# A change to a kernel

A Trainium2 kernel in raw Bass. Each change is traced through the code before it is run; then its result is given, and at the end why.

## The inputs

From the reference program:

~~~python
D_MODEL = 1024
BATCH = 1
SEQ = 4096
DEPTH = 1
DEC_BATCH = 1
DEC_SEQ = 2048
PAST_LEN = 128
HEAD_DIM = 64
N_ATTN_HEADS = 12
D_ATTN = N_ATTN_HEADS * HEAD_DIM
N_FOURIER_GROUPS = 4
FOURIER_GROUP = 64
D_FOURIER = N_FOURIER_GROUPS * FOURIER_GROUP
D_MIX = D_ATTN + D_FOURIER
D_IN_PROJ = 4 * D_ATTN + 2 * D_FOURIER
PATTERNS = ((128, 1), (512, 4), (2048, 16))
BLOCK = 64
N_BUCKETS = 32
MAX_DISTANCE = 1024
RMS_EPS = 1e-6
NEG = -1e30
kernel_name = "hybrid_dilated_attn_fnet_encoder"
_drawn_inputs = setup_inputs
def setup_inputs(seed: int = 0) -> dict:
    key = jax.random.key(seed)
    ks = jax.random.split(key, 10)
    f32 = jnp.float32
    x_prompt = jax.random.normal(ks[0], (BATCH, SEQ, D_MODEL), f32)
    x_sample = jax.random.normal(ks[1], (DEC_BATCH, DEC_SEQ, D_MODEL), f32)
    norm_g = 1.0 + 0.01 * jax.random.normal(ks[2], (DEPTH, D_MODEL), f32)
    w_in = jax.random.normal(ks[3], (DEPTH, D_MODEL, D_IN_PROJ), f32) * D_MODEL ** -0.5
    q_norm_g = 1.0 + 0.01 * jax.random.normal(ks[4], (DEPTH, HEAD_DIM), f32)
    k_norm_g = 1.0 + 0.01 * jax.random.normal(ks[5], (DEPTH, HEAD_DIM), f32)
    rel_bias = 0.1 * jax.random.normal(ks[6], (N_BUCKETS, N_ATTN_HEADS), f32)
    w_four = jax.random.normal(ks[7], (DEPTH, N_FOURIER_GROUPS, FOURIER_GROUP, FOURIER_GROUP), f32) * FOURIER_GROUP ** -0.5
    w_out = jax.random.normal(ks[8], (DEPTH, D_MIX, D_MODEL), f32) * D_MIX ** -0.5
    return {"x_prompt": x_prompt, "x_sample": x_sample, "norm_g": norm_g, "w_in": w_in,
            "q_norm_g": q_norm_g, "k_norm_g": k_norm_g, "rel_bias": rel_bias,
            "w_four": w_four, "w_out": w_out}
def setup_inputs(seed=0):
    import zlib
    import numpy as np
    out = dict(_drawn_inputs(seed))
    spreads = {}
    factors = {'norm_g': 8.0, 'q_norm_g': 8.0, 'k_norm_g': 8.0, 'rel_bias': 8.0}
    for name, (base, spread) in spreads.items():
        noise = np.random.default_rng([zlib.crc32(name.encode()), seed]).standard_normal(out[name].shape)
        drawn = base * np.exp(spread * noise) if base else spread * noise
        out[name] = __import__('jax').numpy.asarray(drawn.astype(out[name].dtype))
    for name, factor in factors.items():
        out[name] = (out[name] * factor).astype(out[name].dtype)
    return out
~~~

## The kernel

This version passes the check below. Parts that the changes do not touch are left out, as marked.

~~~python
import math
from contextlib import ExitStack
import numpy as np
import concourse.bass as bass
from concourse import mybir
from concourse.alu_op_type import AluOpType as ALU
F32 = mybir.dt.float32
F32R = mybir.dt.float32r
ACT = mybir.ActivationFunctionType
AX = mybir.AxisListType
P = 128
D = 1024
HD = 64
NH = 12
DA = NH * HD
NG = 4
DF = NG * HD
SEQS = (4096, 2048)
BASES = (0, 4096)
TOKENS = sum(SEQS)
TILES = TOKENS // P
KC = D // P
HALF = 2 * DA + DF
BANK = 512
BUCKETS = 32
MAX_DISTANCE = 1024
EPS = 1e-6
NEG = -1e30
DILS = (1, 4, 16)
TURN, SCORE, EXP, TURN_P = 5, 4, 2, 1
REACH = 64
LINE = 384
VW = HD + 1
VROW = (NH + 1) * VW
# ... lines 35 to 40 stand in the diff
    n = np.abs(rel)
    nf = np.maximum(n, 1).astype(np.float32)
    large = exact + (np.log(nf / np.float32(exact)) / np.float32(math.log(MAX_DISTANCE / exact))
                     * np.float32(half - exact)).astype(np.int32)
    return np.where(rel > 0, half, 0) + np.where(n < exact, n, np.minimum(large, half - 1))
def constants():
    rel = np.arange(LINE) - (LINE // 2 - 1)
    onehot = np.zeros((BUCKETS + 1, len(DILS) * LINE), np.float32)
    for i, dil in enumerate(DILS):
        for j, r in enumerate(rel):
            row = t5_bucket(np.asarray(r * dil)) if abs(r) <= REACH else BUCKETS
            onehot[row, i * LINE + j] = 1.0 if abs(r) <= REACH else NEG
    a = 2 * np.pi * np.outer(np.arange(HD), np.arange(HD)) / HD
# ... lines 54 to 56 left out
    for name, s in zip("ab", SEQS):
        n1 = s // N2
        a = 2 * np.pi * np.outer(np.arange(n1), np.arange(n1)) / n1
        c, sn = np.cos(a), np.sin(a)
        out["c_first_" + name] = np.block([[c, -sn], [-sn, -c]])
        n, k1, k2 = np.arange(N2)[:, None, None], np.arange(n1)[None, :, None], np.arange(N2)[None, None, :]
        a = 2 * np.pi * ((n * (k1 + n1 * k2)) % s) / s
        second = np.concatenate([np.cos(a), np.sin(a)], axis=0) / math.sqrt(s * HD)
        out["c_second_" + name] = second.reshape(2 * N2, n1 * N2)
    return {k: np.ascontiguousarray(v, np.float32) for k, v in out.items()}
class Core:
    def __init__(self, nc, io):
        self.nc, self.io, self.keep = nc, io, ExitStack()
    def sb(self, stack, name, shape, dt=F32):
        return stack.enter_context(self.nc.sbuf_tensor(name, shape, dt))
    def ps(self, stack, name):
        return stack.enter_context(self.nc.psum_tensor(name, [P, BANK], F32))
    def sem(self, name):
        return self.keep.enter_context(self.nc.semaphore(name))
def build(nc, io):
    core = Core(nc, io)
    with core.keep:
        core.ident = core.sb(core.keep, "ident", [P, P])
        core.rstd_x = core.sb(core.keep, "rstd_x", [P, TILES])
        scratch = {"q": [TOKENS, DA], "k": [TOKENS, DA], "v": [TOKENS, VROW], "gate": [TOKENS, D],
                   "ab": [TOKENS, 2 * DF], "four": [TOKENS, DF], "line": [len(DILS), NH, P, LINE],
# ... lines 83 to 94 stand in the diff
        combine(core)
def setup(core):
    nc, io, dram = core.nc, core.io, core.dram
    loaded, cleared, mm_done = (core.sem("setup_" + n) for n in ("loaded", "cleared", "mm_done"))
    with ExitStack() as st:
        onehot = core.sb(st, "onehot", [BUCKETS + 1, len(DILS) * LINE])
        rel = core.sb(st, "rel", [BUCKETS + 1, NH])
        line = core.line
# ... lines 103 to 109 left out
        def _(pool):
            pool.memset(wf[:], 0.0).then_inc(cleared, 1)
            pool.memset(rel[:], 1.0).then_inc(cleared, 1)
        @block.sync
        def _(sp):
            sp.dma_start(core.ident[:], io["c_ident"]).then_inc(loaded, 16)
            sp.dma_start(onehot[:], io["c_onehot"]).then_inc(loaded, 16)
            sp.dma_start(chan[:], io["c_chan"]).then_inc(loaded, 16)
            sp.wait_ge(cleared, 2)
            sp.dma_start(rel[0:BUCKETS, :], io["rel_bias"]).then_inc(loaded, 16)
            for g in range(NG):
                lo = HD * (g % 2)
                sp.dma_start(wf[lo:lo + HD, g // 2, lo:lo + HD], io["w_four"][g]).then_inc(loaded, 16)
        @block.tensor
        def _(pe):
            pe.wait_ge(loaded, 16 * n_loads)
# ... lines 126 to 128 left out
            for gp in range(2):
                for ab in range(2):
                    pe.matmul(ps_chan[gp][:, ab * P:(ab + 1) * P], chan[:, ab * P:(ab + 1) * P], wf[:, gp, :],
                              start=True, stop=True).then_inc(mm_done, 1)
        @block.vector
        def _(dve):
# ... lines 135 to 139 left out
def project(core, half):
    nc, io, dram = core.nc, core.io, core.dram
    name = lambda n: f"p{half}_{n}"
    S = lambda n: core.sem(name(n))
    STAGES, PARTS = 6, 4
    w_in, w_hi_done, w_lo_done = [S(f"w_in{i}") for i in range(STAGES)], S("w_hi_done"), S("w_lo_done")
    gain_in, x_in, ones_done = S("gain_in"), [S("x_in0"), S("x_in1")], S("ones_done")
    sq_done, root_done, mean_done, h_done = S("sq_done"), S("root_done"), S("mean_done"), S("h_done")
    t_done, hi_done, lo_done = S("t_done"), S("hi_done"), S("lo_done")
    mm_done = [S(f"mm_done{c}") for c in range(4)]
    out_done = [S(f"out_done{c}") for c in range(4)]
# ... lines 151 to 153 left out
    stored = [S("stored0"), S("stored1")]
# ... lines 155 to 157 left out
    source = [half * 2 * DA + c * BANK for c in range(3)] + [4 * DA + half * DF]
    in_part = KC // PARTS
    units = [(c, slice(k, k + in_part)) for c in order for k in range(0, KC, in_part)]
    first = lambda t: isinstance(t, int) and t == 0
# ... lines 162 to 178 left out
    with ExitStack() as st:
        sb = lambda n, shape, dt=F32: core.sb(st, name(n), shape, dt)
        w_hi, w_lo = sb("w_hi", [P, KC, HALF], F32R), sb("w_lo", [P, KC, HALF], F32R)
        stage = [sb(f"stage{i}", [P, in_part, BANK]) for i in range(STAGES)]
        gain = sb("gain", [P, KC])
        x = [sb(f"x{i}", [P, D]) for i in range(2)]
        h = [sb(f"h{i}", [P, D]) for i in range(2)]
        h_hi = [sb(f"h_hi{i}", [P, KC, P], F32R) for i in range(2)]
        h_lo = [sb(f"h_lo{i}", [P, KC, P], F32R) for i in range(2)]
        if half == 0:
            squares_x, sumsq_x = sb("squares_x", [P, D]), sb("sumsq_x", [P, 1])
            squares = sb("squares", [P, BANK])
            sumsq, mean, root, inv, work, rstd = (sb(n, [P, 8]) for n in
                                                  ("sumsq", "mean", "root", "inv", "work", "rstd"))
            rows = [sb(f"qk{i}", [P, 2 * DA]) for i in range(2)]
            ab = [sb(f"ab{i}", [P, 2 * DF]) for i in range(2)]
            u, ut = sb("u", [P, DF]), sb("ut", [P, 2 * P])
        else:
            rows = [sb(f"v{i}", [P, VROW]) for i in range(2)]
            gate = [sb(f"gate{i}", [P, D]) for i in range(2)]
            expo, denom = sb("expo", [P, BANK]), sb("denom", [P, BANK])
# ... lines 200 to 203 left out
        def _(pool):
            if half == 1:
                for i in range(2):
                    pool.memset(rows[i][:], 1.0).then_inc(ones_done, 1)
        @block.sync
        def _(sp):
            def load_x(t, s):
                if not early(t):
                    sp.wait_ge(h_done, t - 1)
                sp.dma_start(x[s][:], io["x"][bass.ds(t * P, P), :]).then_inc(x_in[s], 16)
            load_x(0, 0)
            with nc.allow_non_contiguous_dma(reason="a gain per channel, 4 KiB in all"):
                sp.dma_start(gain[:], io["norm_g"].rearrange("(k p) -> p k", p=P)).then_inc(gain_in, 16)
            w_rows = io["w_in"].rearrange("(k p) n -> p k n", p=P)
            for n, (c, ks) in enumerate(units):
                if n >= STAGES:
                    sp.wait_ge(w_lo_done, n - STAGES + 1)
                sp.dma_start(stage[n % STAGES][:, :, 0:width[c]],
# ... lines 222 to 228 stand in the diff
            def step(t, s):
                if not late(t):
                    load_x(t + 2, s)
                for c in range(4):
                    sp.wait_ge(out_done[c], t + 1)
                to = bass.ds(t * P, P)
                if half == 0:
                    sp.dma_start(dram["q"][to, :], rows[s][:, 0:DA]).then_inc(stored[s], 16)
                    sp.dma_start(dram["k"][to, :], rows[s][:, DA:2 * DA]).then_inc(stored[s], 16)
                    sp.dma_start(dram["ab"][to, :], ab[s][:]).then_inc(stored[s], 16)
                else:
                    sp.dma_start(dram["v"][to, :], rows[s][:]).then_inc(stored[s], 16)
                    sp.dma_start(dram["gate"][to, :], gate[s][:]).then_inc(stored[s], 16)
            tiles(sp, step)
            for s in range(2):
                sp.wait_ge(stored[s], 16 * n_stores * (TILES // 2))
            if half == 0:
                sp.wait_ge(lines_out, 16 * len(DILS))
        @block.tensor
        def _(pe):
# ... lines 249 to 257 left out
            def product(t, s, c):
                if not first(t):
                    pe.wait_ge(out_done[c], t)
                cols = slice(c * BANK, c * BANK + width[c])
                for k in range(KC):
                    if first(t) and k % in_part == 0:
                        pe.wait_ge(w_lo_done, PARTS * order.index(c) + k // in_part + 1)
                    for n, (a, b) in enumerate(((h_hi, w_hi), (h_hi, w_lo), (h_lo, w_hi))):
                        ins = pe.matmul(ps[c][:, 0:width[c]], a[s][:, k, :], b[:, k, cols],
                                        start=(k == 0 and n == 0), stop=(k == KC - 1 and n == 2))
                ins.then_inc(mm_done[c], 1)
            def turn_u(t):
                pe.wait_ge(u_done, t + 1)
                for j in range(2):
                    ins = pe.transpose(ps[3][:, DF + j * P:DF + (j + 1) * P], u[:, j * P:(j + 1) * P], core.ident[:])
                ins.then_inc(ut_done, 1)
            def channel_dft(t):
                pe.wait_ge(ut_copied, t + 1)
                to = ps[3][:].rearrange("p (ab j c) -> p ab j c", ab=2, j=2)
                for j in range(2):
                    ins = pe.matmul(to[:, :, j, :], ut[:, j * P:(j + 1) * P],
                                    core.chan_w[:, j, :].rearrange("p (ab c) -> p ab c", ab=2),
# ... lines 280 to 294 left out
        def _(act):
# ... lines 296 to 314 left out
            def values(t, s, c):
                if c == 0 and not early(t):
                    act.wait_ge(stored[s], slot_stores(t, s))
                n = 8 if c == 0 else 4
                act.activation(rows[s][:, 0:NH * VW].rearrange("p (h w) -> p h w", w=VW)[:, 8 * c:8 * c + n, 0:HD],
                               ps[c][:, 0:n * HD].rearrange("p (h w) -> p h w", w=HD),
                               ACT.Copy).then_inc(out_done[0] if c == 0 else v_tail_done, 1)
            def gate_exp(t, c):
                lo = 4 * HD if c == 1 else 0
# ... lines 324 to 343 left out
            def split_w(n):
                c, ks = units[n]
                act.wait_ge(w_in[n % STAGES], 16 * (n // STAGES + 1))
                act.activation(w_hi[:, ks, c * BANK:c * BANK + width[c]], stage[n % STAGES][:, :, 0:width[c]],
                               ACT.Copy).then_inc(w_hi_done, 1)
            act.wait_ge(gain_in, 16)
# ... lines 350 to 360 left out
        def _(dve):
# ... lines 362 to 394 left out
            def slot_free(t, s):
                if not early(t):
                    dve.wait_ge(stored[s], slot_stores(t, s))
            def head_norm(t, s, c, links):
# ... lines 399 to 402 left out
                dve.tensor_scalar(mean[:], sumsq[:], 1.0 / HD, EPS, ALU.mult, ALU.add).then_inc(mean_done, 1)
# ... lines 404 to 410 left out
            def silu(t, s, c, n):
                lo = 4 * HD if c == 1 else 0
                w = slice(lo, width[c])
                at = {3: DA, 1: 0, 2: 4 * HD}[c]
# ... lines 415 to 423 left out
                dve.tensor_tensor(gate[s][:, at:at + width[c] - lo], ps[c][:, w], denom[:, w],
                                  ALU.mult).then_inc(out_done[c], 1)
            def step(t, s):
                links = t * TILE_LINKS + 2 * X_LINKS - (X_LINKS if last(t) else 0)
                if half == 0:
                    dve.wait_ge(mm_done[3], t + 1)
                    dve.tensor_copy(u[:], ps[3][:, 0:DF]).then_inc(u_done, 1)
                if not last(t):
                    split(t + 1, 1 - s)
                if half == 0:
                    for c in range(3):
# ... lines 435 to 438 left out
                        if c == 0:
                            dve.wait_ge(ut_done, t + 1)
                            dve.tensor_copy(ut[:], ps[3][:, DF:2 * DF]).then_inc(ut_copied, 1)
                        if c == 1:
                            dve.wait_ge(ab_done, t + 1)
                            dve.tensor_copy(ab[s][:], ps[3][:]).then_inc(out_done[3], 1)
                else:
                    for n, c in enumerate((3, 1, 2)):
# ... lines 447 to 449 left out
            def split_w(n):
                c, ks = units[n]
                cols = slice(c * BANK, c * BANK + width[c])
                dve.wait_ge(w_hi_done, n + 1)
                dve.tensor_tensor(w_lo[:, ks, cols], stage[n % STAGES][:, :, 0:width[c]], w_hi[:, ks, cols].bitcast(F32),
# ... lines 455 to 458 left out
                if n == PARTS:
                    norm_x(1, 1, X_LINKS)
                split_w(n)
            tiles(dve, step)
class Piece:
    def __init__(self, name, seq, base, level, i):
        self.name, self.seq, self.base, self.level, self.i = name, seq, base, level, i
# ... lines 466 to 515 stand in the diff
                    have = have.rearrange("p (k c) -> p k c", c=DF)
                sp.dma_start(to, have).then_inc(stored[m % OUT], 16)
            def spectrum_stored(name):
# ... lines 519 to 530 stand in the diff
            for m, at in enumerate(pieces):
                store(m)
                while ready < len(pieces) and ready - IN <= m:
                    new = pieces[ready]
                    if new.level == 2:
                        last_g = max(i for i, x in enumerate(pieces) if x.level == 1 and x.name == new.name)
                        if m < last_g + (1 if new.name == "a" else 0):
                            break
                        if new.i == 0:
# ... lines 540 to 550 stand in the diff
                if at.level == 2:
                    pe.wait_ge(fine_in, 32)
                for j in range(BANKS):
                    if m >= 1:
                        pe.wait_ge(out_done[j % 2], BANKS // 2 * (m - 1) + j // 2 + 1)
                    if at.level == 1:
                        ins = pe.matmul(ps[j][0:at.out_rows, :], first[at.name][:], have[:, j * BANK:(j + 1) * BANK],
                                        start=True, stop=True)
                    else:
                        for i in range(2 * j, 2 * j + 2):
                            k1 = at.i * k1s + i
                            ins = pe.matmul(ps[j][0:N2, i % 2 * DF:(i % 2 + 1) * DF],
                                            second[at.name][:, k1 * N2:(k1 + 1) * N2],
                                            have[:, i * DF:(i + 1) * DF], start=True, stop=True)
                    ins.then_inc(mm_done, 1)
        def copies(engine, parity):
            for m, at in enumerate(pieces):
                if m >= OUT:
                    engine.wait_ge(stored[m % OUT], 16 * (m // OUT))
                for j in range(parity, BANKS, 2):
                    engine.wait_ge(mm_done, BANKS * m + j + 1)
                    to, have = result[m % OUT][0:at.out_rows, j * BANK:(j + 1) * BANK], ps[j][0:at.out_rows, :]
                    ins = engine.activation(to, have, ACT.Copy) if parity else engine.tensor_copy(to, have)
                    ins.then_inc(out_done[parity], 1)
        @block.vector
        def _(dve):
            copies(dve, 0)
        @block.scalar
        def _(act):
            copies(act, 1)
class Group:
    def __init__(self, dil, n, start, lo, hi):
        self.dil, self.n, self.start, self.lo, self.w = dil, n, start, lo, hi - lo
        self.chunks = [min(P, self.w - at) for at in range(0, self.w, P)]
class Place:
    def __init__(self, grp, i, s, base, before, following):
        self.grp, self.i, self.s, self.base, self.before, self.following = grp, i, s, base, before, following
        self.nr = i + base
    def pair(self, p_):
        return self.i * PAIRS + (self.base * PAIRS + p_)
    def ahead(self, p_):
        if p_ < PAIRS:
            return self, p_
        if not (isinstance(self.i, int) and self.i == self.grp.n - 1):
            return Place(self.grp, self.i + 1, 1 - self.s, self.base, self.before, self.following), p_ - PAIRS
        return self.following and (self.following, p_ - PAIRS)
def tile_groups():
    a, b = SEQS
    inner, head, tail, alone = (0, 256), (64, 256), (0, 192), (64, 192)
    lane = lambda i, d: i % d
    step = lambda i, d: i // d
    return [
        Group(1, 2, lambda i: i * a, *head),
        Group(1, 2, lambda i: i * b + (a - P), *tail),
        Group(1, a // P - 2, lambda i: i * P + P, *inner),
        Group(1, b // P - 2, lambda i: i * P + (a + P), *inner),
        Group(4, 4 * (a // P // 4 - 2), lambda i: step(i, 4) * (4 * P) + lane(i, 4) + 4 * P, *inner),
        Group(4, 4 * (b // P // 4 - 2), lambda i: step(i, 4) * (4 * P) + lane(i, 4) + (a + 4 * P), *inner),
        Group(4, 8, lambda i: step(i, 4) * a + lane(i, 4), *head),
        Group(4, 8, lambda i: step(i, 4) * b + lane(i, 4) + (a - 4 * P), *tail),
        Group(16, 16, lambda i: i, *head),
# ... lines 612 to 624 stand in the diff
                                                       ("exp_done", "p_turned", "p_copied", "pv_done", "o_copied"))
# ... lines 626 to 635 stand in the diff
        q_hi = [sb(f"q_hi{i}", [P, 2, P], F32R) for i in range(2)]
        q_lo = [sb(f"q_lo{i}", [P, 2, P], F32R) for i in range(2)]
        k_hi = [sb(f"k_hi{i}", [P, 2 * P], F32R) for i in range(2)]
        k_lo = [sb(f"k_lo{i}", [P, 2 * P], F32R) for i in range(2)]
        q_all = [sb(f"q_all{i}", [P, 2, P]) for i in range(2)]
        k_all = [sb(f"k_all{i}", [P, P]) for i in range(2)]
        s_b = [sb(f"s_b{i}", [P, 2, 2 * P]) for i in range(3)]
        p = [sb(f"p{i}", [P, 2, 2 * P]) for i in range(2)]
        p_t = [sb(f"p_t{i}", [P, 2, 2, P]) for i in range(2)]
        ps_t, ps_p = [core.ps(st, f"att_ps_t{i}") for i in range(2)], core.ps(st, "att_ps_p")
        ps_s = [core.ps(st, f"att_ps_s{i}") for i in range(3)]
        ps_o = [core.ps(st, f"att_ps_o{i}") for i in range(2)]
        block = st.enter_context(nc.Block())
        groups = tile_groups()
        split_at = [n for n in range(1, 9)]
        def runs(engine, prologue, tile, between=None):
            done, loads = 0, [0, 0]
            starts = []
            for grp in groups:
                starts.append((done, tuple(loads)))
                done += grp.n
                for s in range(2):
                    loads[s] += 16 * len(grp.chunks) * (grp.n // 2)
            prologue(Place(groups[0], 0, 0, 0, (0, 0), None))
            for n, grp in enumerate(groups):
                if between:
                    between(n)
                base, before = starts[n]
                following = Place(groups[n + 1], 0, 0, *starts[n + 1], None) if n + 1 < len(groups) else None
                half = grp.n // 2
                if half > 1:
                    with engine.Fori(0, half - 1) as it:
                        for s in range(2):
                            tile(Place(grp, it * 2 + s, s, base, before, following), True)
                for s in range(2):
                    tile(Place(grp, grp.n - 2 + s, s, base, before, following), False)
        def wait(engine, semaphore, count):
            if not isinstance(count, int) or count > 0:
# ... lines 674 to 697 stand in the diff
                    sp.dma_start(bias[:, i, :, :], src).then_inc(bias_in[i], 16)
                for k_ in range(KC):
                    sp.dma_start(stage[:, k_, :], io["w_out"][k_ * P:(k_ + 1) * P, :]).then_inc(w_in, 16)
            def tile(at, more):
                if more:
                    load(at, at.i + 2, at.s)
                elif at.following:
                    load(at.following, at.s, at.s)
                wait(sp, o_copied, at.i * 2 + 2 * (at.base + 1))
                wait(sp, biased, at.i * NH + NH * (at.base + 1))
                sp.dma_start(dram["o"][DILS.index(at.grp.dil), bass.ds(at.grp.start(at.i), P, at.grp.dil), :],
                             o[at.s][:]).then_inc(stored[at.s], 16)
            runs(sp, prologue, tile)
            for s in range(2):
                sp.wait_ge(stored[s], 16 * len(DILS) * TILES // 2)
        @block.gpsimd
        def _(pool):
            pool.memset(zeros[:], 0.0).then_inc(cleared, 1)
            for i in range(2):
                pool.memset(q_all[i][:], 0.0).then_inc(cleared, 1)
        @block.tensor
        def _(pe):
            def turn(at, p_):
                grp, s, g = at.grp, at.s, at.pair(p_)
                if p_ == 0:
                    pe.wait_ge(qk_in[s], (at.i - s) * (8 * len(grp.chunks) + 8)
                               + (16 * len(grp.chunks) + 16 + at.before[s] + 8 * at.base))
                wait(pe, qk_copied, g - 1)
                cols = slice(p_ * P, (p_ + 1) * P)
                to = 0
                for j, n in enumerate(grp.chunks):
                    pe.transpose(ps_t[p_ % 2][:, to:to + n], k[s][0:n, j, cols], core.ident[0:n, 0:n])
                    to += n
                pe.transpose(ps_t[p_ % 2][:, 2 * P:3 * P], q[s][:, cols], core.ident[:]).then_inc(turned, 1)
            def score(at, p_):
                w, g, b = at.grp.w, at.pair(p_), p_ % 2
                pe.wait_ge(qk_copied, g + 1)
                for e in range(2):
                    wait(pe, biased, g * 2 + (e - 2))
                    to = ps_s[(2 * p_ + e) % 3][:, 0:w]
                    if w == P:
                        ins = pe.matmul(to, q_all[b][:, e, :], k_all[b][:], start=True, stop=True)
                    else:
                        for n, (x, y) in enumerate(((q_hi, k_hi), (q_hi, k_lo), (q_lo, k_hi))):
                            ins = pe.matmul(to, x[b][:, e, :], y[b][:, 0:w], start=(n == 0), stop=(n == 2))
                    ins.then_inc(scored, 1)
            def turn_p(at, p_):
                g = at.pair(p_)
                wait(pe, p_copied, g)
                for e in range(2):
                    pe.wait_ge(exp_done, g * 2 + (e + 1))
                    for j, n in enumerate(at.grp.chunks):
# ... lines 750 to 752 left out
            def weigh(at, p_):
                chunks = at.grp.chunks
                pe.wait_ge(p_copied, at.pair(p_) + 1)
                b = p_ // 3
                if p_ == 0:
                    pe.wait_ge(v_in[at.s], (at.i - at.s) * (8 * len(chunks)) + (16 * len(chunks) + at.before[at.s]))
                if p_ % 3 == 0:
                    wait(pe, o_copied, at.nr * 2 + (b - 1))
                for e in range(2):
                    col = (2 * p_ + e) * VW
                    to = col - b * 6 * VW
# ... lines 764 to 784 left out
        def _(act):
            def upper(at, p_):
                w, g = at.grp.w, at.pair(p_)
                act.wait_ge(turned, g + 1)
                wait(act, scored, g * 2 - 2)
                to = k_all[p_ % 2][:] if w == P else k_hi[p_ % 2][:, 0:w]
                act.activation(to, ps_t[p_ % 2][:, 0:w], ACT.Copy, scale=gain[:])
                for e in range(1 if w == P else 2):
                    rows = slice(HD * e, HD * (e + 1))
                    ins = act.activation((q_all if w == P else q_hi)[p_ % 2][rows, e, :], ps_t[p_ % 2][rows, 2 * P:3 * P], ACT.Copy)
                ins.then_inc(hi_done, 1)
            def exponent(at, p_):
                for e in range(2):
                    head = NH * VW + 2 * p_ + e
                    act.wait_ge(biased, at.pair(p_) * 2 + (e + 1))
                    if e == 0:
                        wait(act, p_turned, at.pair(p_) - 1)
                    act.activation(p[p_ % 2][:, e, 0:at.grp.w], s_b[p_ % 3][:, e, 0:at.grp.w], ACT.Exp,
                                   bias=o[at.s][:, head:head + 1], scale=-1.0).then_inc(exp_done, 1)
            def copy_p(at, p_):
                g, chunks = at.pair(p_), at.grp.chunks
                act.wait_ge(p_turned, g + 1)
                wait(act, pv_done, g - 1)
                src = ps_p[:].rearrange("p (e j q) -> p e j q", e=2, j=2)
                if chunks == [P, P]:
                    act.activation(p_t[p_ % 2][:], src, ACT.Copy).then_inc(p_copied, 1)
                else:
                    for j, n in enumerate(chunks):
                        ins = act.activation(p_t[p_ % 2][0:n, :, j, :], src[0:n, :, j, :], ACT.Copy)
                    ins.then_inc(p_copied, 1)
            def prologue(at):
                act.wait_ge(gain_done, 1)
                act.wait_ge(cleared, 7)
# ... lines 818 to 822 left out
            def tile(at, more):
                for p_ in range(PAIRS):
                    if at.ahead(p_ + EXP):
                        exponent(*at.ahead(p_ + EXP))
                    if at.ahead(p_ + TURN_P):
                        copy_p(*at.ahead(p_ + TURN_P))
                    if at.ahead(p_ + TURN):
                        upper(*at.ahead(p_ + TURN))
            def split_w(n):
                if n in split_at:
                    k_ = split_at.index(n)
                    act.wait_ge(w_in, 16 * KC)
                    act.activation(core.w_out_hi[:, k_, :], stage[:, k_, :], ACT.Copy).then_inc(w_hi_done, 1)
            runs(act, prologue, tile, split_w)
        @block.vector
        def _(dve):
            dve.wait_ge(table_in, 16 * 4)
            dve.tensor_scalar(gain[:], gain_q[:], gain_k[:], 1.0 / math.sqrt(HD), ALU.mult,
                              ALU.mult).then_inc(gain_done, 1)
            dve.wait_ge(gain_done, 1)
            dve.wait_ge(cleared, 3)
            for part in q_hi + q_lo:
                dve.tensor_copy(part[:], zeros[:]).then_inc(cleared, 1)
            dve.wait_ge(cleared, 7)
            def lower(at, p_):
                w, b = at.grp.w, p_ % 2
                dve.wait_ge(hi_done, at.pair(p_) + 1)
                if w == P:
                    dve.tensor_copy(q_all[b][HD:P, 1, :], ps_t[b][HD:P, 2 * P:3 * P]).then_inc(qk_copied, 1)
                    return
                for e in range(2):
                    rows = slice(HD * e, HD * (e + 1))
                    dve.tensor_tensor(q_lo[b][rows, e, :], ps_t[p_ % 2][rows, 2 * P:3 * P],
                                      q_hi[b][rows, e, :].bitcast(F32), ALU.subtract)
                dve.scalar_tensor_tensor(k_lo[b][:, 0:w], ps_t[p_ % 2][:, 0:w], gain[:], k_hi[b][:, 0:w].bitcast(F32),
                                         ALU.mult, ALU.subtract).then_inc(qk_copied, 1)
            def add_bias(at, p_):
                grp, s, b = at.grp, at.s, p_ % 2
                if p_ == 0 and not (isinstance(at.nr, int) and at.nr < 2):
                    dve.wait_ge(stored[s], (at.nr - s) * 8)
                for e in range(2):
                    head = 2 * p_ + e
                    dve.wait_ge(scored, at.pair(p_) * 2 + (e + 1))
                    wait(dve, exp_done, at.pair(p_) * 2 + (e - 5))
                    dve.sem_inc(waited, 1)
                    dve.tensor_tensor_reduce(s_b[p_ % 3][:, e, 0:grp.w], ps_s[head % 3][:, 0:grp.w],
                                             bias[:, DILS.index(grp.dil), head, grp.lo:grp.lo + grp.w], -1.0, -3 * NEG,
# ... lines 870 to 874 left out
            def prologue(at):
                lower(at, 0)
                dve.wait_ge(bias_in[0], 16)
# ... lines 878 to 880 left out
                for i in range(1, len(DILS)):
                    dve.wait_ge(bias_in[i], 16)
            def tile(at, more):
                for p_ in range(PAIRS):
                    if at.ahead(p_ + TURN):
                        lower(*at.ahead(p_ + TURN))
                    if at.ahead(p_ + SCORE):
                        add_bias(*at.ahead(p_ + SCORE))
                    if p_ % 3 == 2:
                        copy_o(at, p_)
            def split_w(n):
                if n in split_at:
                    k_ = split_at.index(n)
                    dve.wait_ge(w_hi_done, k_ + 1)
                    dve.tensor_tensor(core.w_out_lo[:, k_, :], stage[:, k_, :], core.w_out_hi[:, k_, :].bitcast(F32),
                                      ALU.subtract).then_inc(w_lo_done, 1)
            runs(dve, prologue, tile, split_w)
def combine(core):
    nc, io, dram = core.nc, core.io, core.dram
    S = lambda n: core.sem("out_" + n)
    rows_in, x_in, mix_done = [S("rows_in0"), S("rows_in1")], [S("x_in0"), S("x_in1")], S("mix_done")
    shift_done, exp_done, share_done, acc_done = S("shift_done"), S("exp_done"), S("share_done"), S("acc_done")
    t_done, hi_done, lo_done = S("t_done"), S("hi_done"), S("lo_done")
    mm_done, y_done, chain, stored = S("mm_done"), S("y_done"), S("chain"), [S("stored0"), S("stored1")]
    n_d = len(DILS)
    LOADS = n_d + 2
    LINKS = 11
    first = lambda t: isinstance(t, int) and t == 0
# ... lines 909 to 919 left out
    with ExitStack() as st:
        sb = lambda n, shape, dt=F32: core.sb(st, "out_" + n, shape, dt)
        w_hi, w_lo = core.w_out_hi, core.w_out_lo
        o = [sb(f"o{i}", [P, n_d, OROW]) for i in range(2)]
        gate = [sb(f"gate{i}", [P, D]) for i in range(2)]
        four = [sb(f"four{i}", [P, DF]) for i in range(2)]
        x = [sb(f"x{i}", [P, D]) for i in range(2)]
        least, shift, weight, part = (sb(n, [P, n_d, NH]) for n in ("least", "shift", "weight", "part"))
        total, inv = sb("total", [P, NH]), sb("inv", [P, NH])
        acc, term = sb("acc", [P, DA]), [sb(f"term{i}", [P, DA]) for i in range(2)]
        mix = [sb(f"mix{i}", [P, D]) for i in range(2)]
        m_hi = [sb(f"m_hi{i}", [P, KC, P], F32R) for i in range(2)]
        m_lo = [sb(f"m_lo{i}", [P, KC, P], F32R) for i in range(2)]
        y = [sb(f"y{i}", [P, D]) for i in range(2)]
# ... lines 934 to 937 left out
        def _(sp):
            def load_rows(t, s):
                if not early(t):
                    sp.wait_ge(mix_done, t - 1)
                at = bass.ds(t * P, P)
                for i in range(n_d):
                    sp.dma_start(o[s][:, i, :], dram["o"][i, at, :]).then_inc(rows_in[s], 16)
                sp.dma_start(gate[s][:], dram["gate"][at, :]).then_inc(rows_in[s], 16)
                sp.dma_start(four[s][:], dram["four"][at, :]).then_inc(rows_in[s], 16)
            def load_x(t, s):
                sp.dma_start(x[s][:], io["x"][bass.ds(t * P, P), :]).then_inc(x_in[s], 16)
# ... lines 949 to 953 left out
            def step(t, s):
# ... lines 955 to 957 left out
                sp.dma_start(io["y"][bass.ds(t * P, P), :], y[s][:]).then_inc(stored[s], 16)
# ... lines 959 to 961 left out
            for s in range(2):
                sp.wait_ge(stored[s], 16 * TILES // 2)
        @block.tensor
        def _(pe):
# ... lines 966 to 989 left out
        def _(act):
# ... lines 991 to 1020 left out
        def _(dve):
            def mixed(t, s):
# ... lines 1023 to 1053 left out
                dve.tensor_tensor(mix[s][:, 0:DA], term[0][:], gate[s][:, 0:DA], ALU.mult).then_inc(mix_done, 1)
# ... lines 1055 to 1061 left out
            def add_x(t, s, c):
                dve.wait_ge(mm_done, t * 2 + (c + 1))
                if c == 0:
                    if not early(t):
                        dve.wait_ge(stored[s], (t - s) * 8)
                    dve.wait_ge(x_in[s], (t - s) * 8 + 16)
                cols = slice(c * BANK, (c + 1) * BANK)
                dve.tensor_tensor(y[s][:, cols], ps_y[2 * s + c][:], x[s][:, cols], ALU.add).then_inc(y_done, 1)
# ... lines 1070 to 1080 left out
def kernel(x_prompt, x_sample, norm_g, w_in, q_norm_g, k_norm_g, rel_bias, w_four, w_out):
# ... lines 1082 to 1089 left out
    io = {k: nc.dram_tensor(k, a.shape, mybir.dt.from_np(a.dtype), kind="ExternalInput").ap()
          for k, a in arrays.items()}
    io["y"] = nc.dram_tensor("y", (TOKENS, D), F32, kind="ExternalOutput").ap()
# ... lines 1093 to 1095 left out
~~~

## The check

Each version is built for the chip and then run in the instruction-level simulator with its race detector on. The run must end, and the outputs must be finite and agree with the reference within bounds. A version can fail by a data race, a semaphore race, a deadlock, NaN or inf, wrong values, a read of memory that it has not written, or a refusal by the build. The simulator fills memory that was never written with NaN and refuses most reads of bytes that still belong to an earlier tile.

## Change 1, to the kernel above

~~~diff
--- before.py
+++ after.py
@@ -35,6 +35,7 @@
 OROW = NH * VW + NH
 PAIRS = NH // 2
 N2 = 64
+PIECE = 8 * BANK
 def t5_bucket(rel):
     half = BUCKETS // 2
     exact = half // 2
@@ -83,12 +84,20 @@
                    "o": [len(DILS), TOKENS, OROW],
                    "g_a": [2 * SEQS[0] // N2, N2 * DF], "g_b": [2 * SEQS[1] // N2, N2 * DF]}
         core.dram = {k: nc.dram_tensor("scratch_" + k, s, F32, kind="Internal").ap() for k, s in scratch.items()}
+        core.four_in = core.sb(core.keep, "four_in0", [P, PIECE])
+        core.four_first = {n: core.sb(core.keep, "four_first_" + n, [2 * seq // N2, 2 * seq // N2])
+                           for n, seq in zip("ab", SEQS)}
+        core.four_in_loaded, core.four_table_in = core.sem("four_loaded0"), core.sem("four_table_in")
         with ExitStack() as tables:
             core.chan_w = core.sb(tables, "chan_w", [P, 2, 2 * P])
             core.line = core.sb(tables, "line", [NH, len(DILS) * LINE])
             setup(core)
             project(core, 0)
             project(core, 1)
+        core.q = [core.sb(core.keep, f"att_q{i}", [P, DA]) for i in range(2)]
+        core.k = [core.sb(core.keep, f"att_k{i}", [P, 2, DA]) for i in range(2)]
+        core.gain_q, core.gain_k = (core.sb(core.keep, "att_" + n, [P, 1]) for n in ("gain_q", "gain_k"))
+        core.qk_in, core.gain_in = [core.sem(f"att_qk_in{i}") for i in range(2)], core.sem("att_gain_in")
         fourier(core)
         core.w_out_hi, core.w_out_lo = (core.sb(core.keep, n, [P, KC, D], F32R) for n in ("w_out_hi", "w_out_lo"))
         attention(core)
@@ -222,7 +231,11 @@
                              w_rows[:, ks, source[c]:source[c] + width[c]]).then_inc(w_in[n % STAGES], 16)
                 if n == 0:
                     load_x(1, 1)
-            if half == 0:
+            if half == 1:
+                for n in "ab":
+                    sp.dma_start(core.four_first[n][:], io["c_first_" + n]).then_inc(core.four_table_in, 16)
+                load_piece(core, sp, fourier_pieces()[0], core.four_in, core.four_in_loaded)
+            else:
                 for i in range(len(DILS)):
                     sp.dma_start(dram["line"][i], core.line[:, i * LINE:(i + 1) * LINE]
                                  .rearrange("h (a j) -> h a j", a=1).broadcast_to([NH, P, LINE])).then_inc(lines_out, 16)
@@ -466,50 +479,51 @@
         self.n1 = seq // N2
         self.rows = 2 * self.n1 if level == 1 else 2 * N2
         self.out_rows = 2 * self.n1 if level == 1 else N2
+def fourier_pieces():
+    both, each = list(zip("ab", SEQS, BASES)), PIECE // DF
+    return ([Piece(*seq, 1, i) for seq in both for i in range(N2 // each)]
+            + [Piece(*seq, 2, i) for seq in both for i in range(seq[1] // N2 // each)])
+def load_piece(core, sp, at, to, loaded):
+    each = slice(at.i * PIECE // DF, (at.i + 1) * PIECE // DF)
+    if at.level == 1:
+        src = core.dram["ab"][at.base:at.base + at.seq, :].rearrange("(a b) (s c) -> s a b c", b=N2, s=2)
+    else:
+        src = core.dram["g_" + at.name].rearrange("(s k) (n c) -> s n k c", s=2, c=DF)
+    half = at.rows // 2
+    for part in range(2):
+        sp.dma_start(to[part * half:(part + 1) * half, :].rearrange("p (n c) -> p n c", c=DF),
+                     src[part, :, each, :]).then_inc(loaded, 16)
 def fourier(core):
     nc, io, dram = core.nc, core.io, core.dram
     S = lambda n: core.sem("four_" + n)
     BANKS, IN, OUT = 8, 6, 5
-    cols = BANKS * BANK
-    n2s, k1s = cols // DF, cols // DF
-    both = list(zip("ab", SEQS, BASES))
-    pieces = [Piece(*seq, 1, i) for seq in both for i in range(N2 // n2s)]
-    pieces += [Piece(*seq, 2, i) for seq in both for i in range(seq[1] // N2 // k1s)]
-    table_in, fine_in = S("table_in"), S("fine_in")
-    loaded = [S(f"loaded{i}") for i in range(IN)]
+    k1s = PIECE // DF
+    pieces = fourier_pieces()
+    fine_in = S("fine_in")
+    loaded = [core.four_in_loaded] + [S(f"loaded{i}") for i in range(1, IN)]
     mm_done, out_done = S("mm_done"), [S("dve_out"), S("act_out")]
     stored = [S(f"stored{i}") for i in range(OUT)]
     with ExitStack() as st:
         sb = lambda n, shape: core.sb(st, "four_" + n, shape)
-        first = {n: sb("first_" + n, [2 * seq // N2, 2 * seq // N2]) for n, seq, _ in both}
-        second = {n: sb("second_" + n, [2 * N2, seq]) for n, seq, _ in both}
-        source = [sb(f"in{i}", [P, cols]) for i in range(IN)]
-        result = [sb(f"out{i}", [P, cols]) for i in range(OUT)]
+        first = core.four_first
+        second = {n: sb("second_" + n, [2 * N2, seq]) for n, seq in zip("ab", SEQS)}
+        source = [core.four_in] + [sb(f"in{i}", [P, PIECE]) for i in range(1, IN)]
+        result = [sb(f"out{i}", [P, PIECE]) for i in range(OUT)]
         ps = [core.ps(st, f"four_ps{i}") for i in range(BANKS)]
         block = st.enter_context(nc.Block())
         @block.sync
         def _(sp):
             def load(m):
-                at = pieces[m]
                 if m >= IN:
                     sp.wait_ge(mm_done, BANKS * (m - IN + 1))
-                if at.level == 1:
-                    src = dram["ab"][at.base:at.base + at.seq, :].rearrange("(a b) (s c) -> s a b c", b=N2, s=2)
-                    src = src[:, :, at.i * n2s:(at.i + 1) * n2s, :]
-                else:
-                    src = dram["g_" + at.name].rearrange("(s k) (n c) -> s n k c", s=2, c=DF)
-                    src = src[:, :, at.i * k1s:(at.i + 1) * k1s, :]
-                half = at.rows // 2
-                for part in range(2):
-                    sp.dma_start(source[m % IN][part * half:(part + 1) * half, :]
-                                 .rearrange("p (n c) -> p n c", c=DF), src[part]).then_inc(loaded[m % IN], 16)
+                load_piece(core, sp, pieces[m], source[m % IN], loaded[m % IN])
             def store(m):
                 at = pieces[m]
                 for evac in out_done:
                     sp.wait_ge(evac, BANKS // 2 * (m + 1))
                 have = result[m % OUT][0:at.out_rows, :]
                 if at.level == 1:
-                    to = dram["g_" + at.name][:, at.i * cols:(at.i + 1) * cols]
+                    to = dram["g_" + at.name][:, at.i * PIECE:(at.i + 1) * PIECE]
                 else:
                     to = dram["four"][at.base:at.base + at.seq, :].rearrange("(b a) c -> b a c", a=at.n1)
                     to = to[:, at.i * k1s:(at.i + 1) * k1s, :]
@@ -519,12 +533,9 @@
                 for m, at in enumerate(pieces):
                     if at.level == 1 and at.name == name:
                         sp.wait_ge(stored[m % OUT], 16 * (m // OUT + 1))
-            for n in "ab":
-                sp.dma_start(first[n][:], io["c_first_" + n]).then_inc(table_in, 16)
-            at_once = 4
-            for m in range(IN):
+            for m in range(1, IN):
                 load(m)
-                if m == at_once:
+                if m == 4:
                     for n in "ab":
                         sp.dma_start(second[n][:], io["c_second_" + n]).then_inc(fine_in, 16)
             ready = IN
@@ -540,11 +551,16 @@
                             spectrum_stored(new.name)
                     load(ready)
                     ready += 1
+            for to, g in ((core.gain_q, "q_norm_g"), (core.gain_k, "k_norm_g")):
+                for e in range(2):
+                    sp.dma_start(to[e * HD:(e + 1) * HD, :], io[g].rearrange("(p a) -> p a", a=1)).then_inc(core.gain_in, 16)
+            for i in range(2):
+                load_qk(core, sp, tile_groups()[0], i, i)
             for i in range(OUT):
                 sp.wait_ge(stored[i], 16 * len(range(i, len(pieces), OUT)))
         @block.tensor
         def _(pe):
-            pe.wait_ge(table_in, 32)
+            pe.wait_ge(core.four_table_in, 32)
             for m, at in enumerate(pieces):
                 have = source[m % IN][0:at.rows, :]
                 pe.wait_ge(loaded[m % IN], 32 * (m // IN + 1))
@@ -612,13 +628,20 @@
         Group(16, 16, lambda i: i + a // 2, *tail),
         Group(16, 16, lambda i: i + a, *alone),
     ]
+def load_qk(core, sp, grp, i, s):
+    row = grp.start(i)
+    sp.dma_start(core.q[s][:], core.dram["q"][bass.ds(row, P, grp.dil), :]).then_inc(core.qk_in[s], 16)
+    for j, n in enumerate(grp.chunks):
+        key = row + (grp.lo - REACH + j * P) * grp.dil
+        sp.dma_start(core.k[s][0:n, j, :], core.dram["k"][bass.ds(key, n, grp.dil), :]).then_inc(core.qk_in[s], 16)
 def attention(core):
     nc, io, dram = core.nc, core.io, core.dram
     S = lambda n: core.sem("att_" + n)
-    table_in, bias_in, gain_done, cleared = S("table_in"), [S(f"bias_in{i}") for i in range(3)], S("gain_done"), S("cleared")
+    bias_in, gain_done, cleared = [S(f"bias_in{i}") for i in range(3)], S("gain_done"), S("cleared")
     w_in, w_hi_done, w_lo_done = S("w_in"), S("w_hi_done"), S("w_lo_done")
     hi_done = S("hi_done")
-    qk_in, v_in, stored = ([S(f"{n}{i}") for i in range(2)] for n in ("qk_in", "v_in", "stored"))
+    qk_in, table_in = core.qk_in, core.gain_in
+    v_in, stored = ([S(f"{n}{i}") for i in range(2)] for n in ("v_in", "stored"))
     waited = S("waited")
     turned, qk_copied, scored, biased = S("turned"), S("qk_copied"), S("scored"), S("biased")
     exp_done, p_turned, p_copied, pv_done, o_copied = (S(n) for n in
@@ -626,10 +649,9 @@
     with ExitStack() as st:
         sb = lambda n, shape, dt=F32: core.sb(st, "att_" + n, shape, dt)
         bias = sb("bias", [P, len(DILS), NH, 2 * P])
-        gain_q, gain_k, gain = sb("gain_q", [P, 1]), sb("gain_k", [P, 1]), sb("gain", [P, 1])
+        gain_q, gain_k, gain = core.gain_q, core.gain_k, sb("gain", [P, 1])
         zeros = sb("zeros", [P, 2, P])
-        q = [sb(f"q{i}", [P, DA]) for i in range(2)]
-        k = [sb(f"k{i}", [P, 2, DA]) for i in range(2)]
+        q, k = core.q, core.k
         v = [sb(f"v{i}", [P, 2, VROW]) for i in range(2)]
         o = [sb(f"o{i}", [P, OROW]) for i in range(2)]
         stage = sb("stage", [P, KC, D])
@@ -674,24 +696,19 @@
                 engine.wait_ge(semaphore, count)
         @block.sync
         def _(sp):
-            sp.dma_start(gain_q[0:HD, :], io["q_norm_g"].rearrange("(p a) -> p a", a=1)).then_inc(table_in, 16)
-            sp.dma_start(gain_q[HD:P, :], io["q_norm_g"].rearrange("(p a) -> p a", a=1)).then_inc(table_in, 16)
-            sp.dma_start(gain_k[0:HD, :], io["k_norm_g"].rearrange("(p a) -> p a", a=1)).then_inc(table_in, 16)
-            sp.dma_start(gain_k[HD:P, :], io["k_norm_g"].rearrange("(p a) -> p a", a=1)).then_inc(table_in, 16)
-            def load(at, i, s):
-                grp, row = at.grp, at.grp.start(i)
-                wait(sp, turned, i * PAIRS + PAIRS * (at.base - 1))
-                sp.dma_start(q[s][:], dram["q"][bass.ds(row, P, grp.dil), :]).then_inc(qk_in[s], 16)
-                for j, n in enumerate(grp.chunks):
-                    key = row + (grp.lo - REACH + j * P) * grp.dil
-                    sp.dma_start(k[s][0:n, j, :], dram["k"][bass.ds(key, n, grp.dil), :]).then_inc(qk_in[s], 16)
+            def load_v(at, i, s):
+                grp = at.grp
                 wait(sp, pv_done, i * PAIRS + PAIRS * (at.base - 1))
                 for j, n in enumerate(grp.chunks):
-                    key = row + (grp.lo - REACH + j * P) * grp.dil
+                    key = grp.start(i) + (grp.lo - REACH + j * P) * grp.dil
                     sp.dma_start(v[s][0:n, j, :], dram["v"][bass.ds(key, n, grp.dil), :]).then_inc(v_in[s], 16)
+            def load(at, i, s):
+                wait(sp, turned, i * PAIRS + PAIRS * (at.base - 1))
+                load_qk(core, sp, at.grp, i, s)
+                load_v(at, i, s)
             def prologue(at):
-                load(at, 0, 0)
-                load(at, 1, 1)
+                load_v(at, 0, 0)
+                load_v(at, 1, 1)
                 for i in range(len(DILS)):
                     src = bass.AP(dram["line"].tensor, i * NH * P * LINE + LINE // 2 - 1 - REACH,
                                   [[LINE - 1, P], [P * LINE, NH], [1, 2 * P]])
~~~

### Trace

**Step 1. The hunks in order.**
- Constants: `PIECE = 8 * BANK` = 4096 columns, the old `cols`.
- `build`: `four_in0` [128, 4096], `four_first_a` [128, 128] and `four_first_b` [64, 64] enter `core.keep` before `project`, with two semaphores. After `project`, `att_q0/1`, `att_k0/1` and `att_gain_q/k` enter `core.keep` before `fourier`, with `att_qk_in0/1` and `att_gain_in`.
- `project`, sync queue: half 1 loads both first tables and piece 0. The `lines_out` branch becomes the `else`.
- `fourier_pieces`, `load_piece`: the old list and load code, moved to module level.
- `fourier`: slot 0, its semaphore and the tables come from `core`. The prologue loads pieces 1 to 5. The tail loads the gains and the first two q/k tiles.
- `load_qk`, `attention`: q, k and the gains come from `core`. The prologue keeps only the v loads, bias and weights.

**Step 2. Who writes `ab` before the new early read?** Half 1 reads `core.dram["ab"]` rows 0 to 4095. Half 0 stores them by `sp.dma_start(dram["ab"][to, :], ab[s][:]).then_inc(stored[s], 16)`. At its end the same sync queue runs `sp.wait_ge(stored[s], 16 * n_stores * (TILES // 2))` for both slots. The reading DMA is issued by that queue in the next phase, after full completion counts. The read is ordered.

**Step 3. Indices of `load_piece`.** For piece 0, level 1, `each` is `slice(0, 16)`, since 4096 // 256 = 16. The source is [2, 64, 64, 256] and `src[part, :, each, :]` gives [64, 16, 256]. The target rows `part*64:(part+1)*64` hold 16*256 = 4096 columns. A middle piece, i = 2, gives slice(32, 48). The last level 1 piece, i = 3, gives slice(48, 64), the end of b = 64. At level 2 for `a`, the last i = 3 reaches k = 64 = n1. For `b` the last i = 1 reaches 32. The shapes are the old ones.

**Step 4. Semaphore counts of slot 0 and the tables.** Half 1 raises `four_loaded0` by 32 and `four_table_in` by 32. In `fourier` the PE waits `core.four_table_in` at 32 and `loaded[0]` at 32*(0+1). Piece 6 goes to slot 0 after `mm_done` reaches 8, and the PE then waits 64. The piece 6 load cannot start before piece 0 was consumed, so its increments cannot fill the first count. The prologue runs m = 1 to 5, and `ready = IN` then begins at 6. No piece is skipped or loaded twice.

**Step 5. The q/k prefetch.** `tile_groups()[0]` is `Group(1, 2, lambda i: i * a, *head)`, with width 192 and chunks [128, 64]. Row 0 gives key 0 + (64 - 64 + 0) = 0, then key 128 for 64 rows; row 4096 is alike. Nothing is out of bounds. `qk_in[s]` gets 16 + 32 = 48 per slot. The PE waits, for i = s = 0, `16*2 + 16 + 0 + 0` = 48; for i = 1, s = 1 the first term is 0 and the count is again 48. Later loads still go through `load`, which waits on `turned`. The q and k rows were stored in half 0 and awaited in step 2's wait. The removed prologue wait on `turned` had count 0*6 + 6*(-1) = -6 and, for i = 1, 0, so `wait` emitted nothing.

**Step 6. Gains.** Four loads raise `att_gain_in` by 64 in total. The vector queue waits `table_in` at 16*4, and `table_in` is `core.gain_in`. The count agrees, and both halves of both [128, 1] tensors are written.

**Step 7. Space in `fourier`.** The two new `keep` groups add to a phase with six inputs and five outputs. Bytes per partition:
- ident 512, rstd_x 48*4 = 192;
- first tables 512 + 256 = 768;
- second tables 16384 + 8192 = 24576;
- inputs 6*16384 = 98304, outputs 5*16384 = 81920.

This is the old total, 206272. New are q 2*3072 = 6144, k 2*2*768*4 = 12288 and two gains, 8. The sum is 224712. The Trainium skill's "SBUF — State Buffer" gives 224 KiB active on trn2, less 16 KiB of descriptor scratch, so about 208 KiB usable. The old total fits with about 6,600 bytes left; the new one is over by about 11,900.

**Step 8. Could something have been freed?** `ExitStack() as tables` closes before `core.q` is made, so `chan_w` and `line` are already left out above. Slot 0 is counted once as `core.four_in`. Every remaining object lives through `fourier`. The excess stands.

**Step 9. Space in `project(core, 0)`, which comes earlier.** The buffers are:
- w_hi and w_lo 2*8*1792*4 = 114688;
- stages 6*4096 = 24576; gain 32;
- x, h, h_hi, h_lo 4*8192 = 32768;
- squares_x 4096, sumsq_x 4, squares 2048, six small 192;
- rows 2*6144 = 12288, ab 4096, u and ut 2048.

The phase sums to 196836. Outer tensors are ident 512, rstd_x 192, chan_w 2048 and line 4608, or 7360, giving 204196 before the change. `four_in` and the first tables add 16384 + 768 = 17152, giving 221348. That is about 8,500 bytes over the usable space. The [12, 1152] `line` costs its bytes on all partitions.

**Step 10. Half 1 and `attention`.** In half 1 the common part is 172064, rows 6760, gate 8192, expo and denom 4096, outer 24512: 215624, again over. In `attention`, bias 36864, stage 32768, w_out 65536 and the rest came to about 200796 with the outer tensors. `four_in` and the tables stay alive in `keep`, raising this to 217948. Four phases exceed 208 KiB, none exceeds the raw 229376. The outcome therefore hangs on whether the 16 KiB scratch is reserved, which the Trainium skill states.

**Step 11. Weighing.** The ordering, counts and indices of the prefetches close, the riskiest being the early `ab` read, closed by half 0's `stored` wait. The space does not: the first allocation beyond the limit should come inside `project(core, 0)`, while the program is being built, before any instruction runs. The forecast is a refusal for lack of SBUF; the remaining doubt is the size of the usable partition.

Verdict before the run: the build refuses it (chance of passing: 12 in 100).

### Result

The version was refused by the build.

~~~text
AssertionError: ran out of SBUF while allocating tensor p0_qk1 (dt.float32[128, 1536]); need 6144B, have 3744B (base=225600, top=229344)
  line 95, in build: project(core, 0)
  line 202, in project: rows = [sb(f"qk{i}", [P, 2 * DA]) for i in range(2)]
  line 189, in <lambda>: sb = lambda n, shape, dt=F32: core.sb(st, name(n), shape, dt)
  line 72, in sb: return stack.enter_context(self.nc.sbuf_tensor(name, shape, dt))
~~~

## Trying a fix

Step 9 found it: with the 17152 bytes of `four_in0` and the first tables, `project(core, 0)` exceeds SBUF; `p0_qk1` needs 6144B, 3744B remain. Steps 7 and 10 show the same slip in `fourier`, half 1 and `attention`, so the bytes must come down in all four.

~~~diff
--- before.py
+++ after.py
@@ -85,8 +85,4 @@
                    "g_a": [2 * SEQS[0] // N2, N2 * DF], "g_b": [2 * SEQS[1] // N2, N2 * DF]}
         core.dram = {k: nc.dram_tensor("scratch_" + k, s, F32, kind="Internal").ap() for k, s in scratch.items()}
-        core.four_in = core.sb(core.keep, "four_in0", [P, PIECE])
-        core.four_first = {n: core.sb(core.keep, "four_first_" + n, [2 * seq // N2, 2 * seq // N2])
-                           for n, seq in zip("ab", SEQS)}
-        core.four_in_loaded, core.four_table_in = core.sem("four_loaded0"), core.sem("four_table_in")
         with ExitStack() as tables:
             core.chan_w = core.sb(tables, "chan_w", [P, 2, 2 * P])
@@ -94,7 +90,12 @@
             setup(core)
             project(core, 0)
-            project(core, 1)
-        core.q = [core.sb(core.keep, f"att_q{i}", [P, DA]) for i in range(2)]
-        core.k = [core.sb(core.keep, f"att_k{i}", [P, 2, DA]) for i in range(2)]
+        core.four_in = core.sb(core.keep, "four_in0", [P, PIECE])
+        core.four_first = {n: core.sb(core.keep, "four_first_" + n, [2 * seq // N2, 2 * seq // N2])
+                           for n, seq in zip("ab", SEQS)}
+        core.four_in_loaded, core.four_table_in = core.sem("four_loaded0"), core.sem("four_table_in")
+        project(core, 1)
+        keys = core.four_in[:, 0:4 * DA].rearrange("p (i j c) -> p i j c", i=2, j=2)
+        core.k = [keys[:, i, :, :] for i in range(2)]
+        core.q = [core.four_in[:, 4 * DA:5 * DA], core.sb(core.keep, "att_q1", [P, DA])]
         core.gain_q, core.gain_k = (core.sb(core.keep, "att_" + n, [P, 1]) for n in ("gain_q", "gain_k"))
         core.qk_in, core.gain_in = [core.sem(f"att_qk_in{i}") for i in range(2)], core.sem("att_gain_in")
@@ -555,4 +556,5 @@
                 for e in range(2):
                     sp.dma_start(to[e * HD:(e + 1) * HD, :], io[g].rearrange("(p a) -> p a", a=1)).then_inc(core.gain_in, 16)
+            sp.wait_ge(mm_done, BANKS * len(pieces))
             for i in range(2):
                 load_qk(core, sp, tile_groups()[0], i, i)
@@ -631,5 +633,5 @@
 def load_qk(core, sp, grp, i, s):
     row = grp.start(i)
-    sp.dma_start(core.q[s][:], core.dram["q"][bass.ds(row, P, grp.dil), :]).then_inc(core.qk_in[s], 16)
+    sp.dma_start(core.q[s][:, :], core.dram["q"][bass.ds(row, P, grp.dil), :]).then_inc(core.qk_in[s], 16)
     for j, n in enumerate(grp.chunks):
         key = row + (grp.lo - REACH + j * P) * grp.dil
~~~

With 32-byte rounding, half 0 takes 204224 bytes, half 1 208992, `fourier` 209408 and `attention` 202720; the message implies about 212832 usable. `chan_w` and `line` seem unused after half 0. Both k tiles and q0 reuse 3840 of slot 0's 4096 columns, and the wait for all matmuls covers piece 12, its last reader. Allocation stays last-in first-out. The risks are indexing on views and a left-out use of the tables; both look small. Chance of passing: 84 in 100.

The patched version passed the check.

The run confirms that every phase now fits and that the views index as assumed; it did not run on a chip. The patch cures the fault for the check. It gives up no prefetch: the q/k loads already stood behind the last `store`, whose `out_done` waits imply the added `mm_done` wait. That wait was not tested alone. `four_first` still stays in `core.keep` through `attention` and `combine`, unused.

## Why change 1 failed

A tensor entered in `core.keep` is charged to every phase built until that stack closes, used there or not, and the build holds each phase's sum to 224 KiB less the 16 KiB scratch, as the skill page "SBUF — State Buffer" gives it. Before the change the input slots and first tables were created inside `fourier`, and q and k inside `attention`, so no other phase paid for them.

On a chip. The build refuses this version, so no program exists and nothing reaches a chip.

The trace in hindsight. The forecast was right, by the right cause, and step 9 decided it. Steps 7, 9 and 10 recount to the same sums. The doubt left in steps 10 and 11, whether the 16 KiB scratch is reserved, is settled: the reported base is 16540 bytes above the tensors' sum of 209060, the scratch plus, likely, padding and a small reserve. The overflows named for `fourier`, half 1 and `attention` were not reached by the failing build; the patched version has none of them. The closures of steps 2 to 6 on ordering and counts were not reached by that build either; the patched version, which keeps those loads and counts but puts k and q0 in slot 0, passed the check.

To carry over. When a change moves a buffer to an outer scope, for a prefetch or for any other reason, add up in bytes every phase over which it now lives, starting with the first one built, against 224 KiB less the 16 KiB scratch.
